# A change to a kernel

A Trainium2 kernel in Tile. Each change is traced through the code before it is run; then its result is given, and at the end why.

## The inputs

From the reference program:

~~~python
D_MODEL = 2048
BATCH = 1
SEQ = 512
DEPTH = 2
N_MIXERS = 2
N_FOX = (DEPTH + 1) // 2
N_RWKV = DEPTH // 2
FOX_HEAD_DIM = 64
FOX_HEADS = D_MODEL // FOX_HEAD_DIM
Q_BLOCK = 128
RWKV_HEAD_DIM = 64
RWKV_HEADS = D_MODEL // RWKV_HEAD_DIM
DECAY_LORA = max(32, int(round(1.8 * math.sqrt(D_MODEL) / 32)) * 32)
ICLR_LORA = max(32, int(round(1.8 * math.sqrt(D_MODEL) / 32)) * 32)
VRES_LORA = max(32, int(round(1.3 * math.sqrt(D_MODEL) / 32)) * 32)
N_SHIFT_MIX = 6
NORM_EPS = 1e-6
LNX_EPS = 64e-5
kernel_name = "fox_rwkv7_interleaved_adaln_trunk"
_drawn_inputs = setup_inputs
def setup_inputs(seed: int = 0) -> dict:
    key = jax.random.key(seed)
    ks = iter(jax.random.split(key, 40))
    D, H = D_MODEL, FOX_HEADS
    def nrm(shape, scale):
        return jax.random.normal(next(ks), shape, jnp.float32) * scale
    def uni(shape, lo, hi):
        return jax.random.uniform(next(ks), shape, jnp.float32, minval=lo, maxval=hi)
    return {
        "x": nrm((BATCH, SEQ, D), 1.0),
        "c": nrm((BATCH, D), 1.0),
        "norm_w": 1.0 + nrm((DEPTH, D), 0.02),
        "w_mod": nrm((DEPTH, D, 3 * D), D ** -0.5),
        "b_mod": nrm((DEPTH, 3 * D), 0.02),
        "fox_w_in": nrm((N_FOX, D, 4 * D + H), D ** -0.5),
        "fox_b_f": uni((N_FOX, H), 1.0, 4.0),
        "fox_q_norm_w": 1.0 + nrm((N_FOX, FOX_HEAD_DIM), 0.02),
        "fox_k_norm_w": 1.0 + nrm((N_FOX, FOX_HEAD_DIM), 0.02),
        "fox_w_out": nrm((N_FOX, D, D), D ** -0.5),
        "rwkv_mu": uni((N_RWKV, N_SHIFT_MIX, D), 0.0, 1.0),
        "rwkv_w_in": nrm((N_RWKV, 4, D, D), D ** -0.5),
        "rwkv_w0": uni((N_RWKV, D), -6.0, -1.0),
        "rwkv_w1": nrm((N_RWKV, D, DECAY_LORA), D ** -0.5),
        "rwkv_w2": nrm((N_RWKV, DECAY_LORA, D), 0.5 * DECAY_LORA ** -0.5),
        "rwkv_a0": nrm((N_RWKV, D), 0.1),
        "rwkv_a1": nrm((N_RWKV, D, ICLR_LORA), D ** -0.5),
        "rwkv_a2": nrm((N_RWKV, ICLR_LORA, D), 0.5 * ICLR_LORA ** -0.5),
        "rwkv_v0": nrm((N_RWKV, D), 0.1),
        "rwkv_v1": nrm((N_RWKV, D, VRES_LORA), D ** -0.5),
        "rwkv_v2": nrm((N_RWKV, VRES_LORA, D), 0.5 * VRES_LORA ** -0.5),
        "rwkv_k_k": 0.85 + nrm((N_RWKV, D), 0.02),
        "rwkv_k_a": 1.0 + nrm((N_RWKV, D), 0.02),
        "rwkv_r_k": nrm((N_RWKV, RWKV_HEADS, RWKV_HEAD_DIM), 0.1),
        "rwkv_lnx_w": 1.0 + nrm((N_RWKV, D), 0.02),
        "rwkv_lnx_b": nrm((N_RWKV, D), 0.02),
        "rwkv_w_out": nrm((N_RWKV, D, D), D ** -0.5),
    }
def setup_inputs(seed=0):
    import zlib
    import numpy as np
    out = dict(_drawn_inputs(seed))
    spreads = {}
    factors = {'norm_w': 3.114,
     'fox_q_norm_w': 8.0,
     'fox_k_norm_w': 8.0,
     'rwkv_a0': 3.169,
     'rwkv_v0': 2.924,
     'rwkv_lnx_w': 40.631,
     'rwkv_lnx_b': 39.123,
     'rwkv_k_k': 4.902,
     'rwkv_k_a': 2.676}
    for name, (base, spread) in spreads.items():
        noise = np.random.default_rng([zlib.crc32(name.encode()), seed]).standard_normal(out[name].shape)
        drawn = base * np.exp(spread * noise) if base else spread * noise
        out[name] = __import__('jax').numpy.asarray(drawn.astype(out[name].dtype))
    for name, factor in factors.items():
        out[name] = (out[name] * factor).astype(out[name].dtype)
    return out
~~~

## The kernel

This version passes the check below. Parts that the changes do not touch are left out, as marked.

~~~python
from contextlib import ExitStack, contextmanager
from heapq import heappop, heappush
import numpy as np
import concourse.bass as bass
import concourse.tile as tile
from concourse import mybir
from concourse.masks import make_identity
F = mybir.dt.float32
R = mybir.dt.float32r
AF = mybir.ActivationFunctionType
OP = mybir.AluOpType
AX = mybir.AxisListType
PSUM = bass.MemoryType.PSUM
DRAM = bass.MemoryType.DRAM
P = 128
T = 512
D = 2048
KT = D // P
WK = 4
H = 32
DH = 64
C = 64
NCH = T // C
NJ, UC = 4, 2
NG, NU = KT // NJ, NCH // UC
LW, LA_, LV = 96, 96, 64
NS0 = 32 + 5 * P
NS1 = 6 * P
NL = LW + LA_ + LV
EDEC = float(np.exp(-0.5))
LN2 = float(np.log(2.0))
V_NW, V_BM, V_MU = 0, 2, 8
V_W0, V_A0, V_V0, V_KK, V_KA, V_RK, V_LW, V_LB = 14, 15, 16, 17, 18, 19, 20, 21
V_C = 22
NV = 23
def wtiles(w):
    n = w.shape[1] // P
    return np.ascontiguousarray(w.reshape(KT, P, n, P).transpose(2, 1, 0, 3))
def lay(x, c, norm_w, w_mod, b_mod, fox_w_in, fox_b_f, fox_q_norm_w, fox_k_norm_w,
# ... lines 40 to 63 left out
    o["qkw"] = ac(np.stack([np.tile(fox_q_norm_w[0], 2), np.tile(fox_k_norm_w[0], 2)], 1))
    o["bf"] = ac(fox_b_f.T)
    return {k: ac(v, dtype=np.float32) for k, v in o.items()}
class InOrder:
    def __init__(self, tc, engine):
        self.tc, self.engine, self.on, self.last, self.clock = tc, engine, False, None, None
    def __getattr__(self, name):
        f = getattr(self.engine, name)
        def issue(*a, **k):
            with ExitStack() as s:
                if self.on and self.last is not None:
                    s.enter_context(self.tc.issue_after(self.last.ins))
                self.last = f(*a, **k)
            if self.clock and name in ("matmul", "transpose"):
                o, n = a[0], 1
                for d in o.shape[1:]:
                    n *= d
                w = o.shape[0] if a[1].shape[0] > 64 else o.shape[0] * a[1].shape[0] / P
                self.clock.t += (1 if a[2].dtype == R else 4) * n * w / P / 2400
            return self.last
        return issue
    @contextmanager
    def behind(self):
        on, self.on = self.on, True
        yield
        self.on = on
class Flow:
    def __init__(self):
        self.t, self.n, self.heap = 0, 0, []
    def start(self, at, task):
        self.n += 1
        heappush(self.heap, (at, self.n, task))
    def run(self):
        while self.heap and self.heap[0][0] <= self.t:
            at, _, task = heappop(self.heap)
            d = next(task, None)
            if d is not None:
                self.start(max(at, self.t - 0.8) + d, task)
    def drain(self):
        while self.heap:
            self.t = max(self.t, self.heap[0][0])
            self.run()
def body(ctx, tc, a, out, dbg=None, stop=0):
# ... lines 107 to 110 left out
    cp = ctx.enter_context(tc.tile_pool(name="cp", bufs=1))
    wp = ctx.enter_context(tc.tile_pool(name="wp", bufs=4))
# ... lines 113 to 115 left out
    def act_pool(name, bufs):
        ast.close()
        cur["a"] = ast.enter_context(tc.tile_pool(name=name, bufs=bufs, side="right",
                                                   reuse_waits="tile"))
    pst = ExitStack()
    ctx.callback(pst.close)
    def psum(name, **tags):
        pst.close()
        cur["p"] = pst.enter_context(tc.tile_pool(name=name, bufs=1, space=PSUM,
                                                  reuse_waits="tile"))
        cur["t"] = tags
        assert sum(tags.values()) <= 8
    dr = ctx.enter_context(tc.tile_pool(name="dr", bufs=1, space=DRAM))
    def bank(tag, bufs=None):
        return cur["p"].tile([P, T], F, tag=tag, bufs=cur["t"][tag], name=tag)
    vecs = cp.tile([P, NV, KT], F, name="vecs")
    sp.dma_start(vecs, a["vecs"])
    qkw = cp.tile([P, 2], F, name="qkw")
    bf = cp.tile([32, 1], F, name="bf")
    ident = cp.tile([P, P], F, name="ident")
    make_identity(nc, ident)
    blk = cp.tile([P, P], F, name="blk")
# ... lines 138 to 140 left out
    onesD = cp.tile([P, P], F, name="onesD")
    pool.memset(onesD, 1.0 / D)
    eps = cp.tile([P, 1], F, name="eps")
    pool.memset(eps, 1e-6)
    one = cp.tile([P, 1], F, name="one")
# ... lines 146 to 148 left out
    qwn = cp.tile([P, 1], F, name="qwn")
    pool.tensor_scalar(qwn, qkw[:, 0:1], DH ** -0.5, None, op0=OP.mult)
    bsc = cp.tile([P, 2, KT], F, name="bsc")
    for l in range(2):
        pool.tensor_scalar(bsc[:, l, :], vecs[:, V_BM + 3 * l + 1, :], 1.0, None, op0=OP.add)
    mraw = cp.tile([P, 4, 2 * KT], F, name="mraw")
    shift = cp.tile([P, 2, KT], F, name="shift")
    scale = cp.tile([P, 2, KT], F, name="scale")
    gate = cp.tile([P, 2, KT], F, name="gate")
    lneps = cp.tile([P, 1], F, name="lneps")
    pool.memset(lneps, 64e-5)
    nfloor = cp.tile([P, 1], F, name="nfloor")
    pool.memset(nfloor, -2.0 ** 26 * 1e-24 / DH)
    floor = cp.tile([P, 1], F, name="floor")
    pool.memset(floor, 2.0 ** 26 * 1e-24 / DH)
    oka = cp.tile([P, KT], F, name="oka")
    pool.tensor_scalar(oka, vecs[:, V_KA, :], -1.0, 1.0, op0=OP.mult, op1=OP.add)
    omu = cp.tile([P, 3, KT], F, name="omu")
# ... lines 167 to 169 left out
    lnb = cp.tile([P, 1], F, name="lnb")
    pool.memset(lnb, 10.0 * LN2)
    center = cp.tile([P, P], F, name="center")
    pool.tensor_tensor(out=center, in0=ident, in1=blk, op=OP.subtract)
    blkr = cp.tile([P, P], R, name="blkr")
    centerr = cp.tile([P, P], R, name="centerr")
    vfT = dr.tile([KT, P, T], F, name="vfT")
    x1d = dr.tile([KT, P, T], F, name="x1d")
    qrow = dr.tile([4, H, T], F, name="qrow")
    krow = dr.tile([4, H, T], F, name="krow")
    h1d = dr.tile([KT, P, T + 1], F, name="h1d")
    atd = dr.tile([NG, P, NU, NJ, UC * C], F, name="atd")
    bkd = dr.tile([NG, P, NU, 2, NJ, UC * C], F, name="bkd")
    qtd = dr.tile([KT, P, NCH, C], F, name="qtd")
    mld = dr.tile([4, P, 32, 32], F, name="mld")
    qld = dr.tile([4, P, 32, 32], F, name="qld")
    kTd = dr.tile([KT, P, T], F, name="kTd")
    ipd = dr.tile([NG, P, NU, NJ, UC * C], F, name="ipd")
    aad = dr.tile([KT, P, T], F, name="aad")
    svd = dr.tile([KT, P, T], F, name="svd")
    rTd = dr.tile([NG, P, NU, NJ, UC * C], F, name="rTd")
    vvd = dr.tile([NG, P, NU, NJ, UC * C], F, name="vvd")
    vtd = dr.tile([NG, T, 2, NJ, DH], F, name="vtd")
    ypd = dr.tile([NG, P, NU, NJ, UC * C], F, name="ypd")
    gd = dr.tile([KT, P, T], F, name="gd")
    mxd = dr.tile([3, KT, P, T], F, name="mxd")
    ogd = dr.tile([KT, P, T], F, name="ogd")
    zrd = dr.tile([KT, P, T], F, name="zrd")
    def act_hi(hi, src):
        act.activation(hi, src, AF.Copy)
    def split(hi, lo, src):
        act_hi(hi, src)
        dve.tensor_tensor(out=lo, in0=src, in1=hi, op=OP.subtract)
    def new_act(k):
        hi = cur["a"].tile([P, T], R, tag="hi", name="hi")
        lo = cur["a"].tile([P, T], R, tag="lo", name="lo")
        return hi, lo
    def wload(src, nk, m, tag="", pool_=None, bufs=None):
        q = pool_ or wp
        raw = q.tile([P, nk, m], F, tag="raw" + tag, name="raw", bufs=bufs or (3 if q is wp else None))
        sp.dma_start(raw, src)
        hi = q.tile([P, nk, m], R, tag="whi" + tag, name="whi", bufs=bufs)
        lo = q.tile([P, nk, m], R, tag="wlo" + tag, name="wlo", bufs=bufs)
        split(hi, lo, raw)
        return hi, lo
    def mm3(o, w, k, x, first, last, m0=0, m1=P):
        wh, wl = w
        xh, xl = x
        pe.matmul(o, wh[:, k, m0:m1], xh, start=first, stop=False)
        pe.matmul(o, wl[:, k, m0:m1], xh, start=False, stop=False)
        pe.matmul(o, wh[:, k, m0:m1], xl, start=False, stop=last)
    def proj(src, A):
        o = bank("pj")
        for h in range(0, KT, WK):
            w = wload(src[:, h:h + WK, :], WK, P)
            for k in range(WK):
                mm3(o, w, k, A[h + k], h + k == 0, h + k == KT - 1)
        return o
    mdone = set()
    def mod_unit(mp, cb, l, part, t):
        for h in range(2):
            s = slice(h * D // 2, (h + 1) * D // 2)
            w = mp.tile([P, D // 2], F, tag="wm", name="wm", bufs=3)
# ... lines 233 to 246 left out
    def silu_c(mp):
        cb = mp.tile([P, D], F, name="cb", bufs=1)
        cs = mp.tile([P, KT], F, name="cs", bufs=1)
        i = act.activation(cs, vecs[:, V_C], AF.Silu)
        return cb, cs, i
    def table(name, after):
        with tc.issue_after(after.ins):
            i = act.preload_act_table_set(name)
        return tc.issue_after(i.ins)
    def rstd_of(q, src, e, ev, tag, refine=True, bufs=None):
        r = q.tile([P, T], F, tag=tag, name=tag, bufs=bufs)
        act.activation(r, src, AF.Ln, bias=e)
        act.activation(r, r, AF.Exp, scale=-0.5)
        if refine:
            u = q.tile([P, T], F, tag=tag + "u", name=tag + "u", bufs=1)
            dve.scalar_tensor_tensor(out=u, in0=src, scalar=ev, in1=r, op0=OP.add, op1=OP.mult)
            dve.scalar_tensor_tensor(out=u, in0=u, scalar=-0.5, in1=r, op0=OP.mult, op1=OP.mult)
            dve.scalar_tensor_tensor(out=r, in0=u, scalar=1.5, in1=r, op0=OP.add, op1=OP.mult)
        return r
    def load(q, src, tag, shape=(P, T), bufs=None):
        t = q.tile(list(shape), F, tag=tag, name=tag, bufs=bufs)
        sp.dma_start(t, src)
        return t
    freed, spent = set(), set()
    PLEAD = 4
    def backbone(fl, tiles, at, ready, ends, pairs=(), lead=6, pre=()):
# ... lines 273 to 287 left out
        def fetch(n):
            i, h = parts[n]
            raw = wp.tile([P, WK, P], F, tag="raw", name="raw", bufs=3)
# ... lines 291 to 294 left out
            hi = wp.tile([P, WK, P], R, tag="whi", name="whi")
            lo = wp.tile([P, WK, P], R, tag="wlo", name="wlo")
# ... lines 297 to 300 left out
        def ending(task, i):
            yield from task
            freed.add(i)
# ... lines 304 to 335 left out
    NZ = 9
    A = []
    act_pool("ap0", 16)
    psum("ps0", pj=2, ss=1, S=2, tr=2, pv=1)
    with ExitStack() as s0:
        lq = s0.enter_context(tc.tile_pool(name="lq", bufs=2, reuse_waits="tile"))
# ... lines 342 to 344 left out
        zq = zst.enter_context(tc.tile_pool(name="zs", bufs=1, side="right", reuse_waits="tile"))
        cbp = cst.enter_context(tc.tile_pool(name="cb", bufs=1, side="right", reuse_waits="tile"))
        zs = [zq.tile([P, T], F, name=f"zs{i}") for i in range(NZ)]
        with tc.tile_pool(name="st0", bufs=2, reuse_waits="tile") as q:
# ... lines 349 to 351 left out
            def xload(k):
                x = q.tile([P, T], F, tag=f"r{k}", name=f"x{k}", bufs=1)
                sp.dma_start(x, a["xT"][k])
                xs.append(x)
            def wm_load(n, parts=1):
                if n >= 2 * KT:
                    return
                w = q.tile([P, D], F, tag="wm", name="wm", bufs=3)
                m = D // parts
                for i in range(parts):
                    sp.dma_start(w[:, i * m:(i + 1) * m],
                                 a["wmodT"][0, (1 - n % 2) * KT + n // 2][:, i * m:(i + 1) * m])
                wms.append(w)
            def mod0(n, parts=1):
                if n >= 2 * KT:
                    return
                k, part, w, m = n // 2, 1 - n % 2, wms[n], D // parts
                acc = (bsc[:, 0, k:k + 1] if part else vecs[:, V_BM, k:k + 1])
                for i in range(parts):
                    s = slice(i * m, (i + 1) * m)
                    o = (scale if part else shift)[:, 0, k:k + 1] if i == parts - 1 else \
                        mraw[:, part, i:i + 1]
                    dve.tensor_tensor_reduce(out=w[:, s], in0=w[:, s], in1=cb[:, s], scale=1.0,
                                             scalar=acc, op0=OP.mult, op1=OP.add, accum_out=o)
                    acc = o
            rws, ws = {}, {}
            def w_load(k):
                if k < KT:
                    rws[k] = q.tile([P, 1, NS0], F, tag="raws", name="raw")
                    sp.dma_start(rws[k], a["wst0"][k:k + 1].rearrange("k p n -> p k n"))
            def w_hi(k):
                if k < KT:
                    hi = q.tile([P, 1, NS0], R, tag="whis", name="whi")
                    act_hi(hi, rws[k])
                    ws[k] = hi, q.tile([P, 1, NS0], R, tag="wlos", name="wlo")
            def operand(k):
                if k >= KT:
                    return
                xn = q.tile([P, T], F, tag="xn", name="xn")
# ... lines 391 to 403 left out
            def z_load(n):
                if n < len(zt):
                    j, g = zt[n]
                    zraw[n] = wp.tile([P, WK, P], F, tag="raw", name="raw", bufs=3)
                    sp.dma_start(zraw[n], a["wz"][j][:, g * WK:g * WK + WK, :])
            def z_split(n):
                if n < len(zt):
                    hi = wp.tile([P, WK, P], R, tag="whi", name="whi")
                    lo = wp.tile([P, WK, P], R, tag="wlo", name="wlo")
                    split(hi, lo, zraw.pop(n))
                    zw[n] = hi, lo
            def z_unit(n, i):
                j, g = zt[n]
                if i == 0:
                    zo[n] = bank("pj")
                mm3(zo[n], zw[n], i, A[g * WK + i], i == 0, i == WK - 1)
                if i == WK - 1:
                    zend.append(n)
            def zadds():
                while zend:
                    n = zend.pop(0)
                    j, g = zt[n]
                    if g == 0:
                        act.activation(zs[j], zo.pop(n), AF.Copy)
                    else:
                        dve.tensor_tensor(out=zs[j], in0=zs[j], in1=zo.pop(n), op=OP.add)
# ... lines 430 to 448 left out
            for k in range(KT):
                sq = q.tile([P, T], F, tag=("sq", "xn")[k % 2], name="sq")
# ... lines 451 to 462 left out
            rstd = q.tile([P, T], F, tag="rs0", name="rs0", bufs=1)
# ... lines 464 to 468 left out
            u = q.tile([P, T], F, tag="sq", name="rs0u")
# ... lines 470 to 524 left out
        fl = Flow()
# ... lines 526 to 530 left out
        q = sq0.enter_context(tc.tile_pool(name="at", bufs=2, reuse_waits="tile"))
        cmask = q.tile([P, T], F, name="cmask", bufs=1)
# ... lines 533 to 535 left out
        def until(i):
            while i is not None and i not in ends:
                yield 0.2
        def norm(j, i, o, e):
# ... lines 540 to 543 left out
            sq = q.tile([P, T], F, tag="sq", name="sq", bufs=1)
            act.activation(sq, o, AF.Square)
            yield 0.6
            h = q.tile([P, T], R, tag="sqh", name="h", bufs=1)
            l = q.tile([P, T], R, tag="sql", name="l", bufs=1)
# ... lines 549 to 556 left out
            r = q.tile([P, T], F, tag="rs", name="rs", bufs=1)
# ... lines 558 to 560 left out
            u = q.tile([P, T], F, tag="sq", name="rsu", bufs=1)
# ... lines 562 to 565 left out
            t = q.tile([P, T], F, tag="t", name="t")
# ... lines 567 to 572 left out
        HS = (slice(0, 64), slice(64, 128))
        OFF = [0, 1, 3, 6]
        def gates(fp):
            u, e, lf = (q.tile([P, T], F, tag="Sm", name=n, bufs=3)[0:32] for n in "uel")
# ... lines 577 to 584 left out
            on, cum = (q.tile([P, T], F, tag=f"pT{i}0", name="on", bufs=1)[0:32]
# ... lines 586 to 590 left out
            for i, (sg, row, r0) in enumerate(((1.0, qrow, 2), (-1.0, krow, 0))):
                hr = q.tile([P, T], R, tag=f"k1{i}", name="cr", bufs=1)[0:32]
                pr = q.tile([P, 10 * P], F, tag="pr", name="cs")
# ... lines 594 to 604 left out
        def score(qk, pr, i):
# ... lines 606 to 608 left out
            S = bank("S")
# ... lines 610 to 612 left out
            Sm = q.tile([P, T], F, tag="Sm", name="Sm", bufs=3)
            mx = q.tile([P, 3], F, tag="mx", name="mx", bufs=6)
# ... lines 615 to 622 left out
            rc = q.tile([P, 1], F, tag="rc", name="rc", bufs=4)
            dve.reciprocal(rc, mx[:, 2:3])
            pool.tensor_scalar(pi, pi, rc, 1.0, op0=OP.mult, op1=OP.mult)
        def pair(j):
# ... lines 627 to 629 left out
            qs, ks = (q.tile([68, 2, T], R, tag=n + "2", name=n + "2", bufs=1) for n in "qk")
# ... lines 631 to 633 left out
            for h in range(2):
                s, t = HS[h], HS[1 - h]
                q1, k1 = (q.tile([P, T], R, tag=f"{n}1{h}", name=n + "1", bufs=1)
# ... lines 637 to 652 left out
            for h in range(2):
                prs.append(q.tile([P, 10 * P], F, tag="pr", name="pr"))
# ... lines 655 to 662 left out
            for h in range(2):
                ts = []
                for b in range(4):
# ... lines 666 to 671 left out
                    t = q.tile([P, m], F, tag=f"pT{h}{b}", name="pT", bufs=1)
# ... lines 673 to 687 left out
            t = lq.tile([P, T], F, tag="og", name="og")
# ... lines 689 to 692 left out
        def values(j, o, e):
            yield from until(e)
            vT = q.tile([P, T], F, tag="vT", name="vT", bufs=1)
# ... lines 696 to 702 left out
            v = q.tile([P, 4, P], F, tag="vt", name="vt", bufs=3)
# ... lines 704 to 706 left out
        def first():
            t = lq.tile([P, T], F, tag="z", name="k0")
            act.activation(t, st[2], AF.Copy)
            fl.start(fl.t, norm(0, 0, st[1], None))
            yield 4
            fl.start(fl.t, norm(0, 1, t, None))
            fl.start(fl.t + 4, gates(st[0]))
            yield 4
            fl.start(fl.t, norm(1, 0, st[4], None))
            fl.start(fl.t + 6, values(0, st[3], None))
            yield 3
            fl.start(fl.t, norm(1, 1, st[5], None))
        def zfin(j, o, e):
            yield from until(e)
            z = q.tile([P, T], F, tag="zt", name="zt", bufs=2)
            act.activation(z, o, AF.Copy)
            yield 0.6
            pool.tensor_tensor(out=zs[j], in0=zs[j], in1=z, op=OP.add)
            yield 1.5
            sp.dma_start(zrd[j], zs[j])
        def mods(us):
            for u in us:
                fl.start(fl.t, mod_unit(q, cb, *u))
                yield MOD
        def zed(j, o, e):
            z = lq.tile([P, T], F, tag="z", name="z")
# ... lines 733 to 764 left out
        def gatings():
# ... lines 766 to 771 left out
            xp.append(s0.enter_context(tc.tile_pool(name="x1", bufs=1)))
            gz.append(gst.enter_context(tc.tile_pool(name="gz", bufs=1, reuse_waits="tile")))
# ... lines 774 to 778 left out
        def halve(k, g):
            G.append(new_act(k))
            act_hi(G[k][0], g)
            yield 0.6
            dve.tensor_tensor(out=G[k][1], in0=g, in1=G[k][0], op=OP.subtract)
            ready.add((id(G), k))
        def gathering():
            for k in range(KT - 2):
                while k not in gdone or (id(A), k) not in spent:
                    yield 0.1
                fl.start(fl.t, halve(k, gs[k]))
                yield 0.3
        def output(j, o, e):
            xr = load(lq, a["xT"][j], "z")
            yield from until(e)
            x = xp[0].tile([P, T], F, name=f"x1{j}")
# ... lines 795 to 798 left out
            if j == 0:
                act.preload_act_table_set("natural_log_exp_and_others")
                acc.append(xp[0].tile([P, T], F, name="acc"))
                act.activation(acc[0], x, AF.Square)
            else:
                sq = lq.tile([P, T], F, tag="og", name="sq")
# ... lines 805 to 811 left out
        free = {"g0": 4}
# ... lines 813 to 820 left out
        fl.start(70, mods([(0, 2, t) for t in range(KT)] + [(1, 1, t) for t in range(KT)] +
                         [(1, 0, t) for t in range(KT)] + [(1, 2, t) for t in range(KT)]))
        fl.start(0, gatings())
        tiles = [(a["wz"][j], A, zfin, j, KT - WK) for j in range(NZ)]
# ... lines 825 to 831 left out
        at = {}
# ... lines 833 to 839 left out
        ss = bank("ss")
# ... lines 841 to 848 left out
        A = []
        ks = [bank(t) for t in ("pj", "pj", "x", "x", "S", "S")]
        with tc.tile_pool(name="st1", bufs=2, reuse_waits="tile") as q:
            rws, ws, xns, hps, gms, mks = ({} for _ in range(6))
            def w_load(k):
                if k < KT:
                    rws[k] = q.tile([P, 1, NS1], F, tag="raws", name="raw", bufs=3)
                    sp.dma_start(rws[k], a["wst1"][k:k + 1].rearrange("k p n -> p k n"))
            def w_hi(k):
                if k < KT:
                    hi = q.tile([P, 1, NS1], R, tag="whis", name="whi", bufs=3)
                    act_hi(hi, rws[k])
                    ws[k] = hi, q.tile([P, 1, NS1], R, tag="wlos", name="wlo", bufs=3)
            def hidden(k):
                if k >= KT:
                    return
                xn = q.tile([P, T], F, tag="xn", name="xn")
                dve.scalar_tensor_tensor(out=xn, in0=x1[k], scalar=scale[:, 1, k:k + 1],
                                         in1=rstd1, op0=OP.mult, op1=OP.mult)
                xns[k] = xn
            def shifted(k):
                if k >= KT:
                    return
                xn = xns.pop(k)
                hp = hps[k] = q.tile([P, T + 1], F, tag="hp", name="hp", bufs=5)
                pool.memset(hp[:, 0:1], 0.0)
                act.activation(hp[:, 1:], xn, AF.Identity, bias=shift[:, 1, k:k + 1])
                sp.dma_start(h1d[k], hp)
                g = gms[k] = q.tile([P, T], F, tag="g", name="g", bufs=4)
                act.activation(g, hp[:, 1:], AF.Copy, scale=omu[:, 0, k:k + 1])
            def mix(k):
                if k >= KT:
                    return
                m = mks[k] = q.tile([P, T], F, tag="m", name="m")
                dve.scalar_tensor_tensor(out=m, in0=hps[k][:, 0:T],
                                         scalar=vecs[:, V_MU + 2, k:k + 1], in1=gms.pop(k),
                                         op0=OP.mult, op1=OP.add)
                A.append(new_act(k))
                act_hi(A[k][0], m)
            def mixr(k):
                if k >= KT:
                    return
                m = q.tile([P, T], F, tag="mr", name="mr")
                hp = hps.pop(k)
                act.activation(m, hp[:, 1:], AF.Copy, scale=omu[:, 1, k:k + 1])
                dve.scalar_tensor_tensor(out=m, in0=hp[:, 0:T], scalar=vecs[:, V_MU, k:k + 1],
                                         in1=m, op0=OP.mult, op1=OP.add)
                sp.dma_start(mxd[1, k], m)
            def w_lo(k):
                if k < KT:
                    dve.tensor_tensor(out=ws[k][1], in0=rws.pop(k), in1=ws[k][0],
                                      op=OP.subtract)
            def low(k):
                if k < KT:
                    dve.tensor_tensor(out=A[k][1], in0=mks.pop(k), in1=A[k][0],
                                      op=OP.subtract)
# ... lines 905 to 919 left out
            for k in range(KT):
# ... lines 921 to 929 left out
                for i, o in enumerate(ks):
                    mm3(o, w, 0, A[k], k == 0, k == KT - 1, i * P, (i + 1) * P)
    def col(v, j):
        return vecs[:, v, j:j + 1]
    def c3(t):
        return t.rearrange("p (c t) -> p c t", c=NCH)
    def u3(t):
        return t.rearrange("p (u t) -> p u t", u=NU)
    def of(d, j):
        return d[j // NJ][:, :, j % NJ]
    fl = Flow()
    NK = KT - len(ks)
    mq = ctx.enter_context(tc.tile_pool(name="mq", bufs=2, reuse_waits="tile"))
    vst = ExitStack()
    ctx.callback(vst.close)
    vq = vst.enter_context(tc.tile_pool(name="vq", bufs=2, reuse_waits="tile"))
    pools = ExitStack()
    ctx.callback(pools.close)
    q = pools.enter_context(tc.tile_pool(name="kq", bufs=2, reuse_waits="tile"))
# ... lines 949 to 953 left out
    def until(i):
        while i not in ends:
            yield 0.2
    NHP = 5
    free = {"m": NHP, "eI": 1, "eN": 1, "bk": 1, "B": 1, "gab": 12, "qt": 5, "chunk": 4, "prk": 2, "bv": 2, "z": 2, "sv": 1, "vf": 2}
    rings = {"S": {}, "x": {}}
    def need(tag):
        r = rings[tag]
        while len(r) > 1 and r[len(r) - 2] > fl.t:
            yield 0.2
        r[len(r)] = 1e9
        return len(r) - 1
    def need2(tag):
        r = rings[tag]
        while any(r[i] > fl.t for i in range(max(0, len(r) - 2), len(r))):
            yield 0.1
        n = len(r)
        r[n] = r[n + 1] = 1e9
        return n, n + 1
    def read(tag, n):
        rings[tag][n] = fl.t + 0.7
    def means(q, w, x, th, tl):
        hi = q.tile([P, T], R, tag=th, name="mhi")
        lo = q.tile([P, T], R, tag=tl, name="mlo")
        act_hi(hi, x)
        yield 0.6
        dve.tensor_tensor(out=lo, in0=x, in1=hi, op=OP.subtract)
        yield 1.8
        n = yield from need("S")
        ss = bank("S")
        pe.matmul(ss, w, hi, start=True, stop=False)
        pe.matmul(ss, w, lo, start=False, stop=True)
        return ss, n
    def take(tag):
        while not free[tag]:
            yield 0.2
        free[tag] -= 1
    def mixed(i, to, old, k, m):
        while len(to) < k or k and (id(old), k - 1) not in spent:
            yield 0.1
        to.append(new_act(k))
        act_hi(to[k][0], m)
        yield 0.5
        e = pool if (k + 1) % (2, 2, 99)[i] == 0 else dve
        e.tensor_tensor(out=to[k][1], in0=m, in1=to[k][0], op=OP.subtract)
        ready.add((id(to), k))
        free["m"] += 1
    def mixing(i, to, old):
        for k in range(KT):
            while (i, k) not in premixed:
                yield 0.2
            yield from take("m")
            fl.start(fl.t + 2, mixed(i, to, old, k, load(mq, mxd[i, k], "hp", bufs=NHP)))
            yield 0.1
    premixed = {(1, k) for k in range(KT)}
    def keep(j, o):
        t = mq.tile([P, T], F, tag="z", name="kt")
        act.activation(t, o, AF.Copy)
        yield 1.5
        sp.dma_start(kTd[j], t)
    lspan = ((0, LW), (LW, LW + LA_), (NL - P, NL))
    lb, la = [], []
    def lora_k(q, k):
        if k == 0:
            lb.extend(bank(t) for t in "SSy")
        hp = load(mq, h1d[k], "hp", (P, T + 1), bufs=NHP)
        raw = load(q, a["lora"][k], "rawl", (P, NL))
        yield 4
        wh = q.tile([P, 1, NL], R, tag="whl", name="whl")
        wl = q.tile([P, 1, NL], R, tag="wll", name="wll")
        act_hi(wh[:, 0], raw)
        ns = (1, 4, 3)
        ms = [q.tile([P, T], F, tag=f"m{n}", name="m", bufs=1 + (n == 3)) for n in ns]
        d = q.tile([P, T], F, tag="d", name="d")
        pool.tensor_tensor(out=d, in0=hp[:, 0:T], in1=hp[:, 1:], op=OP.subtract)
        ts = [tuple(q.tile([P, T], R, tag=f"m{x}{n}", name="m" + x) for x in "hl") for n in ns]
        yield 1.4
        for i in range(5):
            if i == 1:
                dve.tensor_tensor(out=wl[:, 0], in0=raw, in1=wh[:, 0], op=OP.subtract)
            if i < 3:
                dve.scalar_tensor_tensor(out=ms[i], in0=d,
                                         scalar=vecs[:, V_MU + ns[i], k:k + 1],
                                         in1=hp[:, 1:], op0=OP.mult, op1=OP.add)
            if 1 <= i < 4:
                act_hi(ts[i - 1][0], ms[i - 1])
            if 2 <= i:
                e = pool if i - 2 < 1 else dve
                e.tensor_tensor(out=ts[i - 2][1], in0=ms[i - 2], in1=ts[i - 2][0],
                                op=OP.subtract)
            yield 0.7
        yield 1
        sp.dma_start(mxd[0, k], ms[2])
        premixed.add((0, k))
        for t, o, (m0, m1) in ((ts[i], lb[i], lspan[i]) for i in (1, 2, 0)):
            mm3(o[0:m1 - m0, :], (wh, wl), 0, t, k == 0, k == KT - 1, m0, m1)
            yield 1
        if k == KT - 1:
            lb.append(None)
    def lora_act(q):
        for o, (m0, m1), fn, nm in zip(lb, lspan, (AF.Tanh, AF.Copy), "wa"):
            t = q.tile([m1 - m0, T], F, tag="t", name="t", bufs=1)
            act.activation(t, o[0:m1 - m0], fn)
            h = q.tile([m1 - m0, T], R, tag=nm + "h", name=nm + "h", bufs=1)
            l = q.tile([m1 - m0, T], R, tag=nm + "l", name=nm + "l", bufs=1)
            split(h, l, t)
            la.append((h, l))
        t = q.tile([2 * LV, T], F, tag="t", name="t", bufs=1)
# ... lines 1062 to 1064 left out
        h = q.tile([2 * LV, T], R, tag="vh", name="vh", bufs=1)
        l = q.tile([2 * LV, T], R, tag="vl", name="vl", bufs=1)
# ... lines 1067 to 1071 left out
    def lora_w(q, g, n):
        nm, rows = (("w2", LW), ("a2", LA_), ("v2", LV))[n]
        raw = load(q, a[nm][:, g * T:(g + 1) * T], "w2r", (rows, T), bufs=3)
        if n == 2:
            wh = q.tile([2 * LV, T], R, tag="v2h", name="v2h", bufs=2)
        else:
            wh = q.tile([rows, T], R, tag="w2h", name="w2h", bufs=4)
            wl = q.tile([rows, T], R, tag="w2l", name="w2l", bufs=4)
# ... lines 1080 to 1088 left out
    def lora_up(q, j, n):
# ... lines 1090 to 1099 left out
        t = q.tile([P, T], F, tag="sig", name="sig", bufs=6)
        yield 0.7
        i = act.activation(t, o, AF.Sigmoid, bias=col(v, j))
        if n == 0:
            yield 0.8
            ip = q.tile([P, T], F, tag="ip", name="ip", bufs=3)
# ... lines 1106 to 1116 left out
    def values(j, o, e):
        while (j, 2) not in ups:
            yield 0.2
        yield from take("vf")
        yield from take("sv")
        sv = load(vq, svd[j], "sv", bufs=1)
        vv = load(vq, vfT[j], "vf", bufs=2)
        yield 5
        yield from until(e)
        dve.tensor_tensor(out=vv, in0=vv, in1=o, op=OP.subtract)
        yield 0.7
        dve.tensor_tensor(out=vv, in0=vv, in1=sv, op=OP.mult)
        free["sv"] += 1
        yield 0.7
        dve.tensor_tensor(out=vv, in0=vv, in1=o, op=OP.add)
        freed.add(e)
        yield 3
        sp.dma_start(of(vvd, j), u3(vv))
        n = yield from need("S")
        tr = bank("S")
        for i in range(4):
            pe.transpose(tr[:, i * P:(i + 1) * P], vv[:, i * P:(i + 1) * P], ident)
        yield 1
        vt = vq.tile([P, 4, P], F, tag="vt", name="vt", bufs=1)
        act.activation(vt, tr.rearrange("p (i c) -> p i c", i=4), AF.Copy)
        read("S", n)
        yield 2.5
        for h in range(2):
            sp.dma_start(vtd[j // NJ].rearrange("(i p) h j d -> h j p i d", i=4)[h, j % NJ],
                         vt[:, :, DH * h:DH * h + DH])
        free["vf"] += 1
        vd.add(j)
    def mixz(q, k):
        yield from take("m")
        hp = load(mq, h1d[k], "hp", (P, T + 1), bufs=NHP)
        yield 5
        m = q.tile([P, T], F, tag="mm", name="m", bufs=2)
        act.activation(m, hp[:, 1:], AF.Copy, scale=omu[:, 2, k:k + 1])
        yield 1.5
        dve.scalar_tensor_tensor(out=m, in0=hp[:, 0:T], scalar=vecs[:, V_MU + 5, k:k + 1],
                                 in1=m, op0=OP.mult, op1=OP.add)
        free["m"] += 1
        yield 1.5
        sp.dma_start(mxd[2, k], m)
        premixed.add((2, k))
    md = set()
    gabs, eIs, qts = {}, [], []
    def keys(q, j):
        ip = q.tile([P, T], F, tag="ip", name="ip", bufs=2)
        sp.dma_start(u3(ip), of(ipd, j))
        kt = load(q, kTd[j], "kt", bufs=2)
        aa = load(q, aad[j], "aa", bufs=2)
        yield 8
        sq = q.tile([P, T], F, tag="sq", name="sq")
        act.activation(sq, kt, AF.Square, scale=col(V_KK, j))
        yield from take("eI")
        eI = eIs[0]
        act.activation(eI[:, :, 1:], c3(ip), AF.Exp, scale=-EDEC)
        yield 2.2
        ss, n = yield from means(q, blkr, sq, "mh", "ml")
        yield 0.7
        t = q.tile([P, T], F, tag="t", name="t")
        act.activation(t, ss, AF.Relu, scale=2.0 ** 26, bias=nfloor)
        read("S", n)
        act.activation(t, t, AF.Ln, bias=floor)
        act.activation(t, t, AF.Exp, scale=-0.5, bias=lnb)
        yield from take("eN")
        eN = q.tile([P, NCH, C], F, tag="eN", name="eN")
        act.activation(eN, c3(ip), AF.Exp, scale=EDEC)
        yield 2
        kk = q.tile([P, NCH, C], F, tag="kk", name="kk")
        dve.scalar_tensor_tensor(out=kk, in0=c3(kt), scalar=col(V_KK, j), in1=c3(t),
                                 op0=OP.mult, op1=OP.mult)
        at = q.tile([P, NCH, C], F, tag="at", name="at", bufs=2)
        yield 0.7
        dve.scalar_tensor_tensor(out=at, in0=kk, scalar=-1.0, in1=eI[:, :, 0:C],
                                 op0=OP.mult, op1=OP.mult)
        free["eI"] += 1
        yield 0.7
        yield from take("bk")
        bk = q.tile([P, 2, NCH, C], F, tag="bk", name="bk")
        dve.tensor_tensor(out=kk, in0=kk, in1=c3(aa), op=OP.mult)
        yield 0.7
        dve.tensor_tensor(out=bk[:, 0], in0=kk, in1=eN, op=OP.mult)
        yield 0.7
        act.activation(aa, aa, AF.Identity, scale=col(V_KA, j), bias=oka[:, j:j + 1])
        yield 0.8
        dve.tensor_tensor(out=kk, in0=c3(aa), in1=c3(kt), op=OP.mult)
        yield 0.7
        dve.tensor_tensor(out=bk[:, 1], in0=kk, in1=eN, op=OP.mult)
        free["eN"] += 1
        yield 1
        sp.dma_start(of(atd, j), u3(at.rearrange("p c t -> p (c t)")))
        for i in range(2):
            sp.dma_start(bkd[j // NJ][:, :, i, j % NJ], u3(bk[:, i].rearrange("p c t -> p (c t)")))
        yield 1.5
        yield from take("gab")
        gab = q.tile([P, 2, 4, C], F, tag="gab", name="gab", bufs=12)
        ns = yield from need2("S")
        gs = [bank("S") for _ in ns]
        for c in range(4):
            for h in range(2):
                pe.matmul(gs[h][:, c * P:(c + 1) * P],
                          bk[HS[h], 0, 2 * c:2 * c + 2].rearrange("p c t -> p (c t)"),
                          at[HS[h], 2 * c:2 * c + 2].rearrange("p c t -> p (c t)"),
                          start=True, stop=True)
        yield 0.7
        for h in range(2):
            g3 = gs[h].rearrange("p (c t) -> p c t", c=4)
            act.activation(gab[0:64, h], g3[0:64, :, 0:C], AF.Copy)
            act.activation(gab[64:128, h], g3[64:128, :, C:P], AF.Copy)
            read("S", ns[h])
            yield 0.7
        gabs[j] = gab
# ... lines 1231 to 1245 left out
    def invert(q, grp):
# ... lines 1247 to 1249 left out
        m = q.tile([P, 32, 32], F, tag="lane", name="lane", bufs=2)
        sp.dma_start(m, mld[grp])
        for s in range(1, 31):
            n = 31 - s
            t = q.tile([P, s, n], F, tag="lt", name="lt")
# ... lines 1255 to 1266 left out
    def inverse(q, js):
        RS = (slice(0, 32), slice(32, 64)), (slice(64, 96), slice(96, 128))
# ... lines 1269 to 1280 left out
        for qt in qs:
            t11 = q.tile([P, NCH, 32], F, tag="t11", name="t11", bufs=2)
# ... lines 1283 to 1296 left out
        for i in range(2):
            us = q.tile([P, NCH, 32], F, tag="us", name="us", bufs=2)
# ... lines 1299 to 1326 left out
    HS = (slice(0, 64), slice(64, 128))
    OS = (slice(64, 128), slice(0, 64))
    QP, GP, svs, staged = [], [], {}, {}
    def stage(q, g, u):
        rt = q.tile([P, NJ, UC, C], F, tag="rt", name="rt", bufs=2)
        sp.dma_start(rt.rearrange("p j c t -> p j (c t)"), rTd[g][:, u])
        bk = q.tile([P, NJ, UC, 2, C], F, tag="bk", name="bk", bufs=2)
# ... lines 1334 to 1340 left out
        prk = q.tile([P, NJ, UC, C], F, tag="prk", name="prk", bufs=2)
        sp.dma_start(prk.rearrange("p j c t -> p j (c t)"), ipd[g][:, u])
        yield STW
        eI = q.tile([P, NJ, UC, C], F, tag="eI", name="eI", bufs=2)
        act.activation(eI, prk, AF.Exp, scale=-EDEC)
        yield 1
        dec = q.tile([P, NJ, UC], F, tag="dec", name="dec", bufs=3)
# ... lines 1348 to 1359 left out
        for c in range(UC):
            yield from take("chunk")
            m = NCH * g + UC * u + c
            L, SV = ([q.tile([P, NJ] + w, F, tag=f"{m}{h}", name=f"{m}{h}", bufs=4)
# ... lines 1364 to 1379 left out
    def products(q, m, c, L, SV, qp, bk, eI, dec):
# ... lines 1381 to 1413 left out
        tok = q.tile([P, NJ, 2, C], F, tag="tok", name="tok", bufs=4)
# ... lines 1415 to 1417 left out
    def bonus(q, g, u, prk):
        vv = q.tile([P, T], F, tag="vv", name="vv", bufs=1)
# ... lines 1420 to 1426 left out
        bv = q.tile([P, T], F, tag="bv", name="bv", bufs=2)
# ... lines 1428 to 1432 left out
    def hop():
        n = fl.t // HOP
        while fl.t // HOP == n:
            yield 0.1
    def recur(q):
        for m in range(NG * NCH):
# ... lines 1439 to 1455 left out
            xs = q.tile([P, NJ, C], F, tag="xs", name="xs", bufs=2)
# ... lines 1457 to 1491 left out
    def normed(q, g, u, y):
        ys = q.tile([P, T], F, tag="ys", name="ys")
        act.activation(ys, y, AF.Copy)
        while (g, u) not in staged:
# ... lines 1496 to 1500 left out
        dc = q.tile([P, T], F, tag="ys", name="dc")
        sq = q.tile([P, T], F, tag="sq", name="sq", bufs=2)
# ... lines 1503 to 1529 left out
    def recept(j, o, e):
        yield from until(e)
        t = mq.tile([P, T], F, tag="z", name="r")
        act.activation(t, o, AF.Copy)
        yield 1.5
        sp.dma_start(of(rTd, j), u3(t))
        rd.add(j)
    def gated(j, o, e):
        yield from until(e)
        yield from take("z")
        z = mq.tile([P, T], F, tag="z", name="z")
# ... lines 1541 to 1543 left out
        while j not in yd:
            yield 0.2
        yp = mq.tile([P, T], F, tag="yp", name="yp", bufs=1)
# ... lines 1547 to 1559 left out
    def halve(k, g):
        G.append(new_act(k))
        act_hi(G[k][0], g)
        yield 0.6
        dve.tensor_tensor(out=G[k][1], in0=g, in1=G[k][0], op=OP.subtract)
        ready.add((id(G), k))
    def gated_act(k, g):
        while len(G) < k or k and (id(Az), k - 1) not in spent:
            yield 0.1
        yield from halve(k, g)
        free["m"] += 1
    def gathering():
        for k in range(KT - 2):
            while k not in zd:
                yield 0.2
            yield from take("m")
            fl.start(fl.t + 2.5, gated_act(k, load(mq, gd[k], "hp", bufs=NHP)))
            yield 0.1
    def output(j, o, e):
        yield from take("m")
        x = load(mq, x1d[j], "hp", bufs=NHP)
        yield from until(e)
        dve.scalar_tensor_tensor(out=x, in0=o, scalar=gate[:, 1, j:j + 1], in1=x,
                                 op0=OP.mult, op1=OP.add)
        sp.dma_start(out[j], x)
        free["m"] += 1
    def kept(j, o, e):
        yield from until(e)
        yield from keep(j, o)
    STW = 5
    DG, DINV = (3,), 32
    HOP = 3.9
    INV, KEY = 54, 9.8
    def side(q):
        for j, o in enumerate(ks):
            fl.start(0, keep(j, o))
        for k in range(KT):
            fl.start(fl.t, lora_k(q, k))
            yield 5.2
        while len(lb) < 4:
            yield 0.2
        yield 0.5
        pools.close()
        q = pools.enter_context(tc.tile_pool(name="uq", bufs=2, reuse_waits="tile"))
        for n in range(3):
            fl.start(fl.t, lora_w(q, 0, n))
        rmask = q.tile([P, NCH, C], F, name="rmask", bufs=1)
# ... lines 1607 to 1611 left out
        for j in range(KT):
            for n in range(3):
# ... lines 1614 to 1616 left out
                yield 0.8
        while len(ups) < 3 * KT:
            yield 0.2
        yield 3
        pools.close()
        kp = pools.enter_context(tc.tile_pool(name="kp", bufs=1, reuse_waits="tile"))
        eIs.append(kp.tile([P, NCH, C + 1], F, name="eI"))
        for i in range(5):
            qts.append(kp.tile([P, NCH, C], F, name=f"qt{i}"))
            for r in (32, 96):
                pool.memset(qts[i][r:r + 32, :, 0:32], 0.0)
        pool.memset(eIs[0][:, :, 0:1], 1.0)
        for j in range(KT):
            if "v" in dbg:
                print("keys", j, fl.t, len(ends))
            fl.start(fl.t, keys(kp, j))
            fl.start(fl.t + 5, mixz(kp, j))
            yield KEY
        while len(qd) < KT or len(premixed) < 3 * KT:
            yield 0.2
        yield 3
        pools.close()
        rk = pools.enter_context(tc.tile_pool(name="rk", bufs=1, reuse_waits="tile"))
        for i in range(4):
            QP.append([rk.tile([P, NJ, C], F, name=f"QP{i}{h}") for h in range(2)])
            GP.append([rk.tile([P, NJ, C], F, name=f"GP{i}{h}") for h in range(2)])
# ... lines 1643 to 1645 left out
        def stages():
            for n in range(NG * NU):
                g, u = divmod(n, NU)
                while any(NJ * g + i not in rd for i in range(NJ)):
                    yield 0.2
                yield from stage(rk, g, u)
        fl.start(fl.t, stages())
        fl.start(fl.t, recur(rk))
    fl.start(0, side(q))
    Av, Ar, Az, G = [], [], [], []
    ready = {(id(A), k) for k in range(KT)}
    at = {}
    tiles = [(a["wk1"][j], A, kept, j) for j in range(KT - NK, KT)]
# ... lines 1659 to 1663 left out
        e.on = True
# ... lines 1665 to 1672 left out
def build(nc, arrays, dbg=(), stop=0):
    a = {k: nc.dram_tensor("in_" + k, v.shape, mybir.dt.from_np(v.dtype),
                           kind="ExternalInput").ap() for k, v in arrays.items()}
    out = nc.dram_tensor("out_0_dram", (KT, P, T), F, kind="ExternalOutput").ap()
    d = {k: nc.dram_tensor("dbg_" + k, s, F, kind="ExternalOutput").ap() for k, s in dbg}
    with tile.TileContext(nc) as tc, ExitStack() as ctx:
        body(ctx, tc, a, out, d, stop)
    return out
def kernel(**inputs):
    import concourse.bacc as bacc
    from concourse.bass_utils import run_bass_kernel_spmd
    arrays = lay(**{k: np.asarray(v) for k, v in inputs.items()})
    nc = bacc.Bacc("TRN2", target_bir_lowering=False, num_devices=1)
    build(nc, arrays)
    r = run_bass_kernel_spmd(nc, [{"in_" + k: v for k, v in arrays.items()}], core_ids=[0])
    o = r.results[0]["out_0_dram"]
    return np.ascontiguousarray(o.reshape(D, T).T)[None]
~~~

## The check

Each version is built for the chip and then run in the instruction-level simulator with its race detector on. The run must end, and the outputs must be finite and agree with the reference within bounds. A version can fail by a data race, a semaphore race, a deadlock, NaN or inf, wrong values, a read of memory that it has not written, or a refusal by the build. The simulator fills memory that was never written with NaN and refuses most reads of bytes that still belong to an earlier tile. Tile gives a tile its slot at its first write; tiles of one tag take their slots in the order in which the code first writes them, while other ready work may be reordered; a deadlock over slots is found when the kernel is built.

## Change 1, to the kernel above

~~~diff
--- before.py
+++ after.py
@@ -29,6 +29,7 @@
 NL = LW + LA_ + LV
 EDEC = float(np.exp(-0.5))
 LN2 = float(np.log(2.0))
+HP = 32
 V_NW, V_BM, V_MU = 0, 2, 8
 V_W0, V_A0, V_V0, V_KK, V_KA, V_RK, V_LW, V_LB = 14, 15, 16, 17, 18, 19, 20, 21
 V_C = 22
@@ -1007,15 +1008,45 @@
             yield 0.1
     premixed = {(1, k) for k in range(KT)}
     def keep(j, o):
-        t = mq.tile([P, T], F, tag="z", name="kt")
+        yield from take("kt")
+        t = nq.tile([P, T], F, tag="kt", name="kt", bufs=NKT)
         act.activation(t, o, AF.Copy)
+        fl.start(fl.t + 1.5, summed(j, t))
         yield 1.5
         sp.dma_start(kTd[j], t)
+    def summed(j, t):
+        yield from take("sq")
+        sq = nq.tile([P, T], F, tag="sq", name="sq")
+        act.activation(sq, t, AF.Square, scale=col(V_KK, j))
+        hi = nq.tile([P, T], R, tag="sh", name="sqh")
+        act_hi(hi, sq)
+        free["kt"] += 1
+        yield 1.8
+        lo = nq.tile([P, T], R, tag="sl", name="sql")
+        dve.tensor_tensor(out=lo, in0=sq, in1=hi, op=OP.subtract)
+        yield 2.2
+        while not nb:
+            yield 0.2
+        w = pick[:, HP - 2 - 2 * j:2 * HP - 2 - 2 * j]
+        pe.matmul(nb[0][0:HP], w, hi, start=len(nd) == 0, stop=False)
+        pe.matmul(nb[0][0:HP], w, lo, start=False, stop=len(nd) == KT - 1)
+        nd.add(j)
+        free["sq"] += 1
+    NKT = 6
+    free.update(kt=NKT, sq=2)
+    nb, nd, rk_ = [], set(), []
+    nst = ExitStack()
+    ctx.callback(nst.close)
+    nq = nst.enter_context(tc.tile_pool(name="nq", bufs=2, side="right", reuse_waits="tile"))
+    pick = nq.tile([P, 2 * HP - 2], R, name="pick", bufs=1)
+    pool.memset(pick.bitcast(F), 0.0)
+    act.activation(pick[:, HP - 2:HP], blk[:, 0:P:DH], AF.Copy)
     lspan = ((0, LW), (LW, LW + LA_), (NL - P, NL))
     lb, la = [], []
     def lora_k(q, k):
         if k == 0:
             lb.extend(bank(t) for t in "SSy")
+            nb.append(bank("y"))
         hp = load(mq, h1d[k], "hp", (P, T + 1), bufs=NHP)
         raw = load(q, a["lora"][k], "rawl", (P, NL))
         yield 4
@@ -1150,7 +1181,7 @@
         yield from take("m")
         hp = load(mq, h1d[k], "hp", (P, T + 1), bufs=NHP)
         yield 5
-        m = q.tile([P, T], F, tag="mm", name="m", bufs=2)
+        m = q.tile([P, T], F, tag="mm", name="m")
         act.activation(m, hp[:, 1:], AF.Copy, scale=omu[:, 2, k:k + 1])
         yield 1.5
         dve.scalar_tensor_tensor(out=m, in0=hp[:, 0:T], scalar=vecs[:, V_MU + 5, k:k + 1],
@@ -1160,33 +1191,29 @@
         sp.dma_start(mxd[2, k], m)
         premixed.add((2, k))
     md = set()
-    gabs, eIs, qts = {}, [], []
+    gabs, eIs, qts, spread = {}, [], [], []
     def keys(q, j):
         ip = q.tile([P, T], F, tag="ip", name="ip", bufs=2)
         sp.dma_start(u3(ip), of(ipd, j))
         kt = load(q, kTd[j], "kt", bufs=2)
         aa = load(q, aad[j], "aa", bufs=2)
         yield 8
-        sq = q.tile([P, T], F, tag="sq", name="sq")
-        act.activation(sq, kt, AF.Square, scale=col(V_KK, j))
         yield from take("eI")
         eI = eIs[0]
         act.activation(eI[:, :, 1:], c3(ip), AF.Exp, scale=-EDEC)
-        yield 2.2
-        ss, n = yield from means(q, blkr, sq, "mh", "ml")
-        yield 0.7
-        t = q.tile([P, T], F, tag="t", name="t")
-        act.activation(t, ss, AF.Relu, scale=2.0 ** 26, bias=nfloor)
-        read("S", n)
-        act.activation(t, t, AF.Ln, bias=floor)
-        act.activation(t, t, AF.Exp, scale=-0.5, bias=lnb)
         yield from take("eN")
         eN = q.tile([P, NCH, C], F, tag="eN", name="eN")
         act.activation(eN, c3(ip), AF.Exp, scale=EDEC)
-        yield 2
+        yield 0.8
+        n = yield from need("S")
+        t = bank("S")
+        pe.matmul(t, spread[0][:, j], rk_[0], start=True, stop=False)
+        pe.matmul(t, spread[0][:, j], rk_[1], start=False, stop=True)
+        yield 0.9
         kk = q.tile([P, NCH, C], F, tag="kk", name="kk")
         dve.scalar_tensor_tensor(out=kk, in0=c3(kt), scalar=col(V_KK, j), in1=c3(t),
                                  op0=OP.mult, op1=OP.mult)
+        read("S", n)
         at = q.tile([P, NCH, C], F, tag="at", name="at", bufs=2)
         yield 0.7
         dve.scalar_tensor_tensor(out=at, in0=kk, scalar=-1.0, in1=eI[:, :, 0:C],
@@ -1619,8 +1646,20 @@
             yield 0.2
         yield 3
         pools.close()
+        while len(nd) < KT:
+            yield 0.2
+        nst.close()
         kp = pools.enter_context(tc.tile_pool(name="kp", bufs=1, reuse_waits="tile"))
         eIs.append(kp.tile([P, NCH, C + 1], F, name="eI"))
+        r = kp.tile([HP, T], F, tag="kk", name="rk")
+        act.activation(r, nb[0][0:HP], AF.Relu, scale=2.0 ** 26, bias=nfloor[0:HP])
+        act.activation(r, r, AF.Ln, bias=floor[0:HP])
+        act.activation(r, r, AF.Exp, scale=-0.5, bias=lnb[0:HP])
+        rk_.extend(kp.tile([HP, T], R, name="rk" + x) for x in "hl")
+        split(*rk_, r)
+        spread.append(kp.tile([HP, KT, P], R, name="spread"))
+        act.activation(spread[0].rearrange("p j (h c) -> p (j h) c", h=2),
+                       ident[0:HP, 0:HP].unsqueeze(2).broadcast_to([HP, HP, DH]), AF.Copy)
         for i in range(5):
             qts.append(kp.tile([P, NCH, C], F, name=f"qt{i}"))
             for r in (32, 96):
~~~

### Trace

1. The diff, hunk by hunk.
 - `HP = 32`: a new module constant.
 - `keep`: tile `kt` moves from `mq` tag `z` to `nq` tag `kt` (6 slots) and starts `summed`.
 - `summed`: tags `sq`, `sh`, `sl` (2 slots each), and one accumulating PSUM tile `nb[0]`, rows 0:32.
 - Setup: counters `kt=6`, `sq=2`; pool `nq` on the right; `pick` [128, 62] fp32r.
 - `lora_k`: one more `bank("y")`.
 - `mixz`: tag `mm` goes from 2 slots to the pool's 1.
 - `keys`: square, `means` and the Relu/Ln/Exp chain go; two matmuls from `spread` and `rk_` into an `S` bank replace them, and DVE reads that bank.
 - `side`: waits for `nd`, closes `nq`, and builds `r` (tag `kk`), `rk_` and `spread` in `kp`.

2. Indices of `pick`. `w = pick[:, HP - 2 - 2 * j:2 * HP - 2 - 2 * j]`: j=0 gives 30:62, j=7 gives 16:48, j=15 gives 0:32. All stay inside 62 columns and are 32 wide. The nonzero columns 30 and 31 land at output rows 2j and 2j+1: 0,1; 14,15; 30,31. `center` is `ident` minus `blk`, and the old path used `blkr` for head means, so columns 0 and 64 of `blk` are the two head selectors with the mean weight (the lines filling `blk` are left out). Memset covers every column before ACT overwrites two; both writes go to one tile, so they are ordered.

3. Does the accumulation over 16 j's survive arbitrary order? `start=len(nd) == 0` is tested in the same slice that issues both matmuls and `nd.add(j)`. No other task runs between them, so exactly one task starts and the sixteenth stops. The Trainium skill on PSUM says that a `first_mm` clears the bits over the bank and the written quadrants; rows 0:32 are one whole quadrant, and the first matmul writes all 32 rows by 512 columns. Later ones add zero outside rows 2j, 2j+1. No second group opens in that bank while `nb[0]` lives. Closed.

4. Is there a bank for `nb`? `ks` uses pj, pj, x, x, S, S, and `lb` takes S, S, y. The `psum` call for this layer is left out. Two pj, two x and two S leave at most two for y under `assert sum(tags.values()) <= 8`. With two, `lb[2]` and `nb[0]` each have a slot. With one, the `nb` write would hold it until the Relu, after the LoRA phase, and `lb[2]` would never get it. The printed lines permit two but do not show the number; this stays a residual risk. Any y user in `lora_up` (left out) would then rotate through one slot, which delays but does not by itself form a cycle.

5. Start of the pipeline. Six `keep` tasks take `kt` at time 0: 6 to 0, so all six ACT copies are traced, including those releasing the S banks which `lb` needs. `summed` 0 and 1 take `sq`; tasks 2 to 5 wait. `nb` is appended in the first slice of `lora_k(q, 0)`, started directly after the keeps. Matmul 0 follows about 5.5 into the flow and returns `sq`; then task 2 writes the third `sq`, `sh`, `sl`, whose earlier readers are already traced. A middle `kept`, j=10, takes `kt` once a Square and Copy have returned one. No wait depends on something behind itself.

6. Can `kt` be overwritten before `sp.dma_start(kTd[j], t)`? `free["kt"] += 1` only paces tracing; the tile's release covers all its accessors, the DMA included. The DMA is scheduled 1.5 after the copy, at or before the same time as `summed`, and depends only on that copy. Closed.

7. Closing `nq`. `while len(nd) < KT` precedes `nst.close()`, so no `summed` has allocations left, and each kTd DMA was traced at least about 4 units before its matmul. `kp` opens afterwards with tile-wise reuse waits. All 16 entries arrive: six from `side`, ten from `kept` for j in `range(KT - NK, KT)`, the first listed backbone tiles with `ready` already holding A.

8. The reciprocal norm. Relu, Ln and Exp use the same scale and bias as before on 32 rows; `nfloor[0:HP]`, `floor[0:HP]`, `lnb[0:HP]` are [32,1] written by pool memsets at the start or earlier (`lnb` included). `r` shares tag `kk` (one slot, 2 KiB per partition either way); its last readers, the two halves of `split`, are traced before the first `kk`. `rk_` has two tiles, so `split(*rk_, r)` receives hi, lo, src.

9. The spread. The rearranged view is [32, 32, 64]; entry (p, jh, c) is `ident[p, jh]`. Hence `spread[0][:, j]` [32,128] has a one where p = 2j + h for columns 64h to 64h+63. Matmul with `rk_` [32,512] returns row 2j+h on each head's 64 partitions: j=15 gives rows 30 and 31. hi plus lo restores the fp32 value to near rounding. Values agree with the old `t`.

10. Operand legality. `kk` on DVE reads `c3(kt)` in SBUF and `c3(t)` in PSUM: one PSUM tensor input, which the Trainium skill's PSUM page allows. Output is SBUF. ACT reads PSUM rows 0:32 of `nb` and writes SBUF. K=32 matmuls start at partition 0, both in the same row tile, so no cross-row-tile write to one bank arises. `pool.memset(pick.bitcast(F), 0.0)` touches SBUF only. Whether the builder objects to fp32r bytes zeroed through an fp32 view, the Trainium skill does not say; zero needs no rounding.

11. The S ring in `keys`. `need("S")` reserves one entry; `read("S", n)` follows after the DVE read, 0.9 later, with no `take` between. `need2` further on therefore cannot wait for a task that waits for it. `eI` and `eN` are taken in that order by each j; j frees `eI` after `at` and `eN` after `bk[:, 1]`, which needs only `bk`. No circular take.

12. `mm` with one slot. Does mixz k+1 write `m` before mixz k has traced its DVE op and DMA? At pace `KEY = 9.8`, ACT for k is at 5 after its take, DMA at 8, the next ACT at 14.8: clear. If `take("m")` delays two tasks and releases them within 1.5, ACT would stand in order on a release that needs a DVE op traced later, and a cycle could form. The starts of `mixing` that compete for `m` are left out. Possible, not shown.

13. Space. During the LoRA phases `nq` adds 12 + 4 + 4 + 4 KiB plus 248 bytes. In `kp`, sq, mh, ml, t and one mm slot go (10 KiB) while `rk_` and `spread` add 4 + 8 KiB. The totals cannot be formed because `lora_w`, `lora_up` and `inverse` lines are left out.

14. Weighing. No printed line leads to a certain fault. Residual risks in order: a build refusal over space, then a slot cycle through y or `mm`. The riskiest new access is the long-lived accumulation in `nb[0]`; it closes with `start=len(nd) == 0`, evaluated in the same slice as `nd.add(j)`, and with `while len(nd) < KT` ahead of the Relu. The forecast is a pass.

Verdict before the run: it passes the check (chance of passing: 70 in 100).

### Result

The version passed the check.

## Why change 1 passed

A near version deadlocked:

~~~text
DeadlockException: Deadlock detected!
Tile hp_11786 (needed by I-11787, InstDMACopy from kernel.py::77) is waiting for a slot of tag 'hp' (without tag= or offset=, a tile's tag is its name) of pool 'mq' (bufs=5); all of that tag's slots are held by hp_11433, hp_11514, hp_11575, hp_11648, hp_11719.
Tile sq_11401 (needed by I-11402, InstActivation from kernel.py::77) is waiting for a slot of tag 'sv' of pool 'vq' (bufs=1); all of that tag's slots are held by sq_11395.
[cut]
~~~

From that version to this one:

~~~diff
--- before.py
+++ after.py
@@ -1009,17 +1009,21 @@
     premixed = {(1, k) for k in range(KT)}
     def keep(j, o):
-        t = mq.tile([P, T], F, tag="z", name="kt")
+        yield from take("kt")
+        t = nq.tile([P, T], F, tag="kt", name="kt", bufs=NKT)
         act.activation(t, o, AF.Copy)
-        sq = vq.tile([P, T], F, tag="sv", name="sq", bufs=1)
-        act.activation(sq, o, AF.Square, scale=col(V_KK, j))
-        hi = vq.tile([P, T], R, tag="vf", name="sqh", bufs=2)
-        act_hi(hi, sq)
+        fl.start(fl.t + 1.5, summed(j, t))
         yield 1.5
         sp.dma_start(kTd[j], t)
-        fl.start(fl.t, summed(j, sq, hi))
-    def summed(j, sq, hi):
-        lo = vq.tile([P, T], R, tag="vf", name="sql", bufs=2)
+    def summed(j, t):
+        yield from take("sq")
+        sq = nq.tile([P, T], F, tag="sq", name="sq")
+        act.activation(sq, t, AF.Square, scale=col(V_KK, j))
+        hi = nq.tile([P, T], R, tag="sh", name="sqh")
+        act_hi(hi, sq)
+        free["kt"] += 1
+        yield 1.8
+        lo = nq.tile([P, T], R, tag="sl", name="sql")
         dve.tensor_tensor(out=lo, in0=sq, in1=hi, op=OP.subtract)
-        yield 2.5
+        yield 2.2
         while not nb:
             yield 0.2
@@ -1028,6 +1032,12 @@
         pe.matmul(nb[0][0:HP], w, lo, start=False, stop=len(nd) == KT - 1)
         nd.add(j)
+        free["sq"] += 1
+    NKT = 6
+    free.update(kt=NKT, sq=2)
     nb, nd, rk_ = [], set(), []
-    pick = vq.tile([P, 2 * HP - 2], R, name="pick", bufs=1)
+    nst = ExitStack()
+    ctx.callback(nst.close)
+    nq = nst.enter_context(tc.tile_pool(name="nq", bufs=2, side="right", reuse_waits="tile"))
+    pick = nq.tile([P, 2 * HP - 2], R, name="pick", bufs=1)
     pool.memset(pick.bitcast(F), 0.0)
     act.activation(pick[:, HP - 2:HP], blk[:, 0:P:DH], AF.Copy)
@@ -1637,8 +1647,9 @@
         yield 3
         pools.close()
+        while len(nd) < KT:
+            yield 0.2
+        nst.close()
         kp = pools.enter_context(tc.tile_pool(name="kp", bufs=1, reuse_waits="tile"))
         eIs.append(kp.tile([P, NCH, C + 1], F, name="eI"))
-        while len(nd) < KT:
-            yield 0.2
         r = kp.tile([HP, T], F, tag="kk", name="rk")
         act.activation(r, nb[0][0:HP], AF.Relu, scale=2.0 ** 26, bias=nfloor[0:HP])
~~~

Six `keep` tasks start together at flow time 0, so the weak place is slot order within one tag between `keep` and `summed`. In the near version each `keep` wrote `sq` (tag `sv`, one slot) and `hi` (tag `vf`, two slots), while `lo`, also tag `vf`, came only in `summed`, 1.5 later. The second `sq` needs the first one's slot. That slot's last reader is the subtract writing the first `lo`, and in tag order this `lo` stands behind the other five `hi` tiles, the first of which needs the second `sq`. The message prints that wait: `sq_11401` waits for tag `sv`, held by `sq_11395`. The five held `hp` slots are likely a consequence.

In the passing code `yield from take("sq")` admits two `summed` tasks against two slots each of `sq`, `sh` and `sl`. `free["sq"] += 1` comes after the subtract and both matmuls are traced, so every slot a third task needs has its releasing readers already in the code order. `hi` and `lo` no longer share a tag. The six unpaced copies use `kt`, which has `NKT = 6` slots.

The rule that decides is the check's statement: tiles of one tag are first written in code order, and a slot deadlock is found at build.

On a chip. No chip run of this version is shown, and a pass in the simulator leaves that open.

The trace in hindsight. Step 5 decided it: six `kt` slots, two `sq` permits, and earlier readers traced before the third task writes. It did not say that separate `sh` and `sl` tags matter, and step 14 named `nb[0]` as riskiest instead.

Step 11 is false in "which needs only `bk`": between `take("eN")` and `free["eN"] += 1` the code also waits in `need("S")`. The same step's "No circular take" rests on the left-out return of `bk`.

The recounted figures hold: 5.5 to the first matmul, ten `kept` tiles, 24 KiB plus 248 bytes for `nq`, 10 KiB removed and 12 KiB added in `kp`.

The pass settles for this build the doubts over the y banks, the single `mm` slot, the space and the fp32 view of `pick`.

To carry over. When tasks started together write temporaries from few slots and their last readers are traced in a later slice, list each tag's first writes in code order, and check that a counter no larger than the slots holds the next writer until those readers are traced.
